# A change to a kernel

A Trainium2 kernel in raw Bass. Each change is traced through the code before it is run; then its result is given, and at the end why.

## The inputs

From the reference program:

~~~python
D_MODEL = 1024
BATCH = 1
SEQ = 1024
DEPTH = 1
MEM_LEN = 256
EPS = 1e-6
CONV_WIDTH = 3
A_WIDTH = D_MODEL // 2
HEAD_DIM = 64
ATTN_WIDTH = D_MODEL // 2
N_Q_HEADS = ATTN_WIDTH // HEAD_DIM
N_KV_HEADS = N_Q_HEADS // 4
KV_WIDTH = N_KV_HEADS * HEAD_DIM
WINDOW = 128
BLOCK = 128
ROPE_THETA = 500000.0
ROT_DIM = HEAD_DIM // 4
MEM_HEADS = 4
MEM_HEAD_DIM = D_MODEL // 8
MEM_WIDTH = MEM_HEADS * MEM_HEAD_DIM
N_BRANCHES = 3
IN_SIZES = (A_WIDTH, A_WIDTH, A_WIDTH, A_WIDTH,
            ATTN_WIDTH, KV_WIDTH, KV_WIDTH, ATTN_WIDTH,
            MEM_WIDTH, MEM_WIDTH,
            N_BRANCHES * D_MODEL)
IN_WIDTH = sum(IN_SIZES)
kernel_name = "hybrid_gated_conv_swa_memxattn_block"
_drawn_inputs = setup_inputs
def setup_inputs(seed: int = 0) -> dict:
    key = jax.random.key(seed)
    ks = jax.random.split(key, 14)
    f32 = jnp.float32
    nrm = lambda k, shape, fan_in: jax.random.normal(k, shape, f32) * (fan_in ** -0.5)
    gain = lambda k, shape: 1.0 + 0.05 * jax.random.normal(k, shape, f32)
    return {
        "x": jax.random.normal(ks[0], (BATCH, SEQ, D_MODEL), f32),
        "mem": jax.random.normal(ks[1], (BATCH, MEM_LEN, D_MODEL), f32),
        "g_pre": gain(ks[2], (DEPTH, D_MODEL)),
        "w_in": nrm(ks[3], (DEPTH, D_MODEL, IN_WIDTH), D_MODEL),
        "w_conv": nrm(ks[4], (DEPTH, CONV_WIDTH, A_WIDTH), CONV_WIDTH),
        "attn_sink": 0.5 * jax.random.normal(ks[5], (DEPTH, N_Q_HEADS), f32),
        "g_mem": gain(ks[6], (DEPTH, D_MODEL)),
        "w_mem_kv": nrm(ks[7], (DEPTH, D_MODEL, 2 * MEM_WIDTH), D_MODEL),
        "w_up_a": nrm(ks[8], (DEPTH, A_WIDTH, D_MODEL), A_WIDTH),
        "w_up_b": nrm(ks[9], (DEPTH, ATTN_WIDTH, D_MODEL), ATTN_WIDTH),
        "w_up_m": nrm(ks[10], (DEPTH, MEM_WIDTH, D_MODEL), MEM_WIDTH),
        "w_out": nrm(ks[11], (DEPTH, D_MODEL, D_MODEL), D_MODEL),
        "g_post": gain(ks[12], (DEPTH, D_MODEL)),
    }
def setup_inputs(seed=0):
    import zlib
    import numpy as np
    out = dict(_drawn_inputs(seed))
    spreads = {}
    factors = {'attn_sink': 64.0, 'g_mem': 8.0, 'w_up_b': 5.012}
    for name, (base, spread) in spreads.items():
        noise = np.random.default_rng([zlib.crc32(name.encode()), seed]).standard_normal(out[name].shape)
        drawn = base * np.exp(spread * noise) if base else spread * noise
        out[name] = __import__('jax').numpy.asarray(drawn.astype(out[name].dtype))
    for name, factor in factors.items():
        out[name] = (out[name] * factor).astype(out[name].dtype)
    return out
~~~

## The kernel

This version passes the check below. Parts that the changes do not touch are left out, as marked.

~~~python
from contextlib import ExitStack, contextmanager
import numpy as np
import concourse.bass as bass
from concourse import mybir
P = 128
D = 1024
SEQ = 1024
KC = D // P
NB = SEQ // P
HALF = 512
AW = D // 2
AC = AW // P
HEAD = 64
GROUP = 4
HEADS = 8
MEM = 256
MHEADS = 4
WIN = 3 * P
EPS = 1e-6
ROPE_THETA = 500000.0
ROT = HEAD // 4
F32 = mybir.dt.float32
F32R = mybir.dt.float32r
ALU = mybir.AluOpType
ACT = mybir.ActivationFunctionType
AX = mybir.AxisListType
T_QKV = 0
T_CONV = T_QKV + 2 + AC
T_MA = T_CONV + 4 * AC
T_ZB = T_MA + 2 * KC
T_MQ = T_ZB + AC
T_MEM = T_MQ + AC
T_MB = T_MEM + 2 * MHEADS
T_ZM = T_MB + 2 * KC
T_MM = T_ZM + AC
T_OUT = T_MM + 2 * KC
Q0, K0, V0, QZ0, P0, PT0, VW0, SIG0, AREA_A = 0, 4096, 5120, 6144, 7168, 8704, 10240, 11008, 12288
MK0, MV0, MX0, MNH0, MNL0 = 4096, 5120, 6144, 8192, 10240
MP0, MPT0, MPH0, MQZ0 = 6144, 7168, 8192, 9216
GP0, TO0 = 8192, 9216
QRAW0, SWAP0, COS0, SIN0, ROT0, VT0 = 0, 1024, 2048, 3072, 4096, 5120
CU0, CS0, TA0 = 2048, 6144, 7168
def await_count(eng, sem, count):
    if not (isinstance(count, int) and count == 0):
        eng.wait_ge(sem, count)
class Chain:
    def __init__(self, eng, sem):
        self.eng, self.sem, self.base, self.inside, self.turn = eng, sem, 0, 0, None
    def link(self, ins):
        self.inside += 1
        ins.then_inc(self.sem, 1)
        at = self.base + self.inside
        if self.turn is not None:
            i, first, per = self.turn
            at = (i - first) * per + at if first else i * per + at
        self.eng.wait_ge(self.sem, at)
    @contextmanager
    def loop(self, first, end, per):
        self.base, self.inside = self.base + self.inside, 0
        with self.eng.Fori(first, end) as i:
            self.turn = (i, first, per)
            yield i
        assert self.inside == per, (self.inside, per)
        self.base, self.inside, self.turn = self.base + per * (end - first), 0, None
def hybrid_layer(nc, x, mem, w8, wup, wmem, wout, g_pre, g_mem, g_post, w_conv, sink,
                 cos, sin, mask, ident_in, out):
    ctx = ExitStack()
    with ctx:
        def sb(name, shape, dt=F32):
            return ctx.enter_context(nc.sbuf_tensor(name, shape, dt))
        def psum(name, shape):
            return ctx.enter_context(nc.psum_tensor(name, shape, F32))
        def sem(name):
            return ctx.enter_context(nc.semaphore(name))
        h_hi = sb("h_hi", [P, KC, SEQ], F32R)
        h_lo = sb("h_lo", [P, KC, SEQ], F32R)
        y_hi = sb("y_hi", [P, AC, SEQ], F32R)
        y_lo = sb("y_lo", [P, AC, SEQ], F32R)
        area_m = sb("area_m", [P, KC * SEQ])
        raw = sb("raw", [P, 2, D])
        w_hi = sb("w_hi", [P, 2, D], F32R)
        w_lo = sb("w_lo", [P, 2, D], F32R)
        with nc.sbuf_tensor("area_a", [P, AREA_A], F32) as area_a:
            pass
        area_r = sb("area_r", [P, AREA_A], F32R)
        maskb = sb("maskb", [P, 5 * P])
        ident = sb("ident", [P, P])
        gpre = sb("gpre", [P, KC])
        gmem = sb("gmem", [P, KC])
        wconv = sb("wconv", [P, 3, AC])
        sinkb = sb("sinkb", [P, HEADS])
        st = sb("st", [P, 12, 8])
        merged = area_m[:, :].rearrange("p (k s) -> p k s", k=KC)
        qT = area_a[:, Q0:K0].rearrange("p (c s) -> p c s", c=AC)
        kT = area_a[:, K0:K0 + SEQ]
        vtok = area_a[:, V0:V0 + SEQ].rearrange("p (b d) -> p b d", b=NB)
        qz = area_a[:, QZ0:QZ0 + 2 * GROUP * P].rearrange("p (g h q) -> p g h q", g=2, h=GROUP)
        probs = area_a[:, P0:P0 + GROUP * WIN].rearrange("p (h k) -> p h k", h=GROUP)
        probsT = area_a[:, PT0:PT0 + 3 * GROUP * P].rearrange("p (j h q) -> p j h q", j=3, h=GROUP)
        vwin = area_a[:, VW0:VW0 + 3 * 2 * P].rearrange("p (j g d) -> p j g d", j=3, g=2)
        sig = area_a[:, SIG0:SIG0 + SEQ]
        conv_c = area_m[:, CS0:CS0 + SEQ]
        conv_cu = area_m[:, CU0:CU0 + SEQ + 2]
        conv_t = area_m[:, TA0:TA0 + SEQ]
        q_raw = area_m[:, QRAW0:QRAW0 + SEQ]
        q_swap = area_m[:, SWAP0:SWAP0 + SEQ]
        cosb = area_m[:, COS0:COS0 + SEQ]
        sinb = area_m[:, SIN0:SIN0 + SEQ]
        rot_t = area_m[:, ROT0:ROT0 + SEQ]
# ... lines 110 to 127 left out
        sa = psum("sa", [P, 3, HALF])
# ... lines 129 to 141 left out
        var_made, root_made, xs_made = sem("var_made"), sem("root_made"), sem("xs_made")
        x_turned, h_hi_made, h_made = sem("x_turned"), sem("h_hi_made"), sem("h_made")
        hi_made, lo_made = sem("hi_made"), sem("lo_made")
        tile_done = sem("tile_done")
        up_half_done = sem("up_half_done")
        drained = [sem(f"drained{p}") for p in range(2)]
        swapped, roped = sem("swapped"), sem("roped")
        v_turned, v_made = sem("v_turned"), sem("v_made")
        sig_made, y_made, y_hi_made, y_ready = sem("sig_made"), sem("y_made"), sem("y_hi_made"), sem("y_ready")
        q_staged, v_staged = sem("q_staged"), sem("v_staged")
        scored, masked, nm_ready, exped = sem("scored"), sem("masked"), sem("nm_ready"), sem("exped")
        p_ready, turned, pt_act, pt_dve = sem("p_ready"), sem("turned"), sem("pt_act"), sem("pt_dve")
        pv_done, o_taken = sem("pv_done"), sem("o_taken")
        memx_ready, mem_turned, mn_made = sem("memx_ready"), sem("mem_turned"), sem("mn_made")
        mq_staged, mscored, mnm_ready, mexped = sem("mq_staged"), sem("mscored"), sem("mnm_ready"), sem("mexped")
        mp_ready, mturned, merged_done = sem("mp_ready"), sem("mturned"), sem("merged_done")
        wo_hi_made, wo_lo_made = sem("wo_hi_made"), sem("wo_lo_made")
        mb_hi_made, mb_lo_made = sem("mb_hi_made"), sem("mb_lo_made")
        out_half_done = sem("out_half_done")
# ... lines 161 to 164 left out
        def _(sp):
            for b in range(NB):
                sp.dma_start(area_m[:, b * D:(b + 1) * D], x[b * P:(b + 1) * P, :]).then_inc(x_landed[b], 16)
                if b == 1:
                    sp.dma_start(ident[:, :], ident_in).then_inc(ident_landed, 16)
# ... lines 170 to 182 left out
            def merge_loads(sp, i, t0, w8_0, up0):
                sp.wait_ge(lo_made, 2 * i + (t0 - 1))
                sp.dma_start(raw[:, 0, :], w8[i + w8_0]).then_inc(raw_landed[0], 16)
                sp.wait_ge(lo_made, 2 * i + t0)
                sp.dma_start(raw[:, 1, 0:AW], wup[i + up0]).then_inc(raw_landed[1], 16)
# ... lines 188 to 219 left out
            with sp.Fori(0, NB // 2 - 1) as i:
                for p in range(2):
                    sp.wait_ge(out_ready, 2 * i + (p + 1))
                    sp.dma_start(out[bass.ds((2 * i + p) * P, P), :], tout[:, p, :]).then_inc(stored[p], 16)
                    sp.dma_start(raw[:, p, :], x[bass.ds((2 * i + (p + 2)) * P, P), :]).then_inc(xres_landed[p], 16)
            sp.wait_ge(out_ready, NB - 1)
            sp.dma_start(out[SEQ - 2 * P:SEQ - P, :], tout[:, 0, :]).then_inc(stored[0], 16)
# ... lines 227 to 233 left out
        def _(pool):
            def low_part(p, nth, width=D):
                pool.wait_ge(hi_made, nth)
                nc.gpsimd.tensor_tensor(w_lo[:, p, 0:width], raw[:, p, 0:width], w_hi[:, p, 0:width].bitcast(F32),
                                        ALU.subtract).then_inc(lo_made, 1)
            low_part(0, 1)
            pool.wait_ge(x_turned, 8)
# ... lines 241 to 250 left out
        def _(pe):
            def product(t_half, p, chunks, src_hi, src_lo, nth, first=0, last=None, ready=None):
                last = 2 * chunks if last is None else last
                if first == 0:
                    await_count(pe, drained[p], t_half)
                for step in range(first, last):
                    half, k = divmod(step, chunks)
# ... lines 258 to 269 left out
                    elif k == chunks - 1 and chunks == AC:
                        mm.then_inc(up_half_done, 1)
            def from_h(i, t0, q=0, first=0, last=None, ready=None):
                product((t0 + q) // 2 + i, q % 2, KC, h_hi, h_lo, 2 * i + (t0 + q + 1),
                        first, last, ready)
            def from_y(i, t0, first=0, last=None):
                product(t0 // 2 + i, 1, AC, y_hi, y_lo, 2 * i + (t0 + 2), first, last)
            spare = [sa[:, 0, :], sa[:, 1, :], sa[:, 2, :], pv[:, :]]
            def turn_x(n):
                half, k = divmod(n, KC)
                if k == 0:
                    pe.wait_ge(xs_made, 2 * half + 2)
                if n >= 4:
                    pe.wait_ge(h_made, n - 3)
                for b in range(4):
                    src = area_m[:, (4 * half + b) * D + k * P:(4 * half + b) * D + (k + 1) * P]
                    mm = pe.transpose(spare[n % 4][:, b * P:(b + 1) * P], src, ident[:, :])
                mm.then_inc(x_turned, 1)
            def turn_then_wait(step):
                if step % KC == 0:
                    for n in range(step, step + 4):
                        turn_x(n)
                elif step % KC <= 4:
                    turn_x(step + 3)
                pe.wait_ge(h_made, step + 1)
            pe.wait_ge(ident_landed, 32)
            for q in range(2 + AC):
                p = q % 2
                from_h(0, T_QKV, q, ready=turn_then_wait if q == 0 else None)
                if q == 2:
                    pe.wait_ge(drained[1], 1)
                    for n in range(2):
                        for b in range(4):
                            mm = pe.transpose(sa[:, n, b * P:(b + 1) * P],
                                              vT[:, (4 * n + b) * P:(4 * n + b + 1) * P], ident[:, :])
                        mm.then_inc(v_turned, 1)
            def conv_tile(j, q):
                product(2 * j + (T_CONV + q) // 2, q % 2, KC, h_hi, h_lo, 4 * j + (T_CONV + q + 1))
            with pe.Fori(0, AC - 1) as j:
                for q in range(4):
                    conv_tile(j, q)
            def scores(i, g, window):
                if g == 0:
                    pe.wait_ge(q_staged, i + 1)
                for h in range(GROUP):
                    b = h % 2
                    if h < 2:
                        await_count(pe, pt_dve, 2 * i + g)
                        await_count(pe, pt_act, 4 * i + 2 * g)
                        pe.wait_ge(v_made, 2)
                    else:
                        pe.wait_ge(masked, 8 * i + (4 * g + h - 1))
                    pe.matmul(sa[:, b, 0:WIN], qz[:, g, h, :], window, start=True, stop=True).then_inc(scored, 1)
            def turn_probs(i, g):
                pe.wait_ge(p_ready, 2 * i + (g + 1))
                for j, bank in enumerate((2, 0, 1)):
                    for h in range(GROUP):
                        mm = pe.transpose(sa[:, bank, h * P:(h + 1) * P], probs[:, h, j * P:(j + 1) * P], ident[:, :])
                    mm.then_inc(turned, 1)
            def values(i, g):
                if g == 0:
                    pe.wait_ge(v_staged, i + 1)
                    await_count(pe, o_taken, i)
                for j in range(3):
                    if j == 1:
                        pe.wait_ge(pt_dve, 2 * i + (g + 1))
                    else:
                        pe.wait_ge(pt_act, 4 * i + (2 * g + 1 + j // 2))
                    mm = pe.matmul(pv[:, :], vwin[:, j, g, :], probsT[:, j, :, :].rearrange("p h q -> p (h q)"),
                                   start=(g == 0 and j == 0), stop=(g == 1 and j == 2))
                mm.then_inc(pv_done, 1)
            def merge_a(i, window, first=False):
                if not first:
                    scores(i, 0, window)
                    values(i - 1, 1)
                from_h(i, T_MA, 0, 0, 10)
                turn_probs(i, 0)
                from_h(i, T_MA, 0, 10, 12)
                scores(i, 1, window)
                values(i, 0)
                from_h(i, T_MA, 0, 12)
                if first:
                    pe.wait_ge(y_ready, AC)
                from_y(i, T_MA, 0, 6)
                turn_probs(i, 1)
                from_y(i, T_MA, 6)
            for q in range(3):
                conv_tile(AC - 1, q)
            scores(0, 0, kT[:, 0:WIN])
            conv_tile(AC - 1, 3)
            merge_a(0, kT[:, 0:WIN], first=True)
            with pe.Fori(1, NB - 1) as i:
                merge_a(i, kT[:, bass.ds((i - 1) * P, WIN)])
            merge_a(NB - 1, kT[:, SEQ - WIN:SEQ])
            values(NB - 1, 1)
            with pe.Fori(0, AC // 2) as i:
                for q in range(2):
                    from_h(i, T_ZB, q)
            for q in range(AC):
                from_h(0, T_MQ, q)
                if q == 1:
                    pe.wait_ge(memx_ready, 1)
                    for n in range(4):
# ... lines 373 to 437 left out
            with pe.Fori(0, KC) as i:
                from_h(i, T_MM)
                pe.wait_ge(y_ready, 3 * AC)
                from_y(i, T_MM)
            def out_block(i, p, first=False, last=False):
                b_no = 2 * i + p
                pe.wait_ge(drained[p], T_OUT // 2 + i)
# ... lines 445 to 468 left out
        def _(act):
            def split_next(p, t_half, nth):
                act.wait_ge(raw_landed[p], 16 * t_half + 16)
                nc.scalar.activation(w_hi[:, p, :], raw[:, p, :], ACT.Copy).then_inc(hi_made, 1)
            def after_tile(t0, per, i, p):
                act.wait_ge(tile_done, per * i + (t0 + 1))
                split_next(p, (per // 2) * i + (t0 + 2) // 2, per * i + (t0 + 3))
            act.wait_ge(st_cleared, 1)
            nc.scalar.activation(st[:, 11, 0:1], st[:, 10, 0:1], ACT.Sqrt)
            def high_of_h(n):
                half, k = divmod(n, KC)
                bank = [sa[:, 0, :], sa[:, 1, :], sa[:, 2, :], pv[:, :]][n % 4]
                act.wait_ge(x_turned, n + 1)
                nc.scalar.activation(h_hi[:, k, half * HALF:(half + 1) * HALF], bank, ACT.Identity,
                                     scale=gpre[:, k:k + 1]).then_inc(h_hi_made, 1)
            def square_sum(b):
                act.wait_ge(x_landed[b], 16)
                nc.scalar.activation(area_a[:, b * D:(b + 1) * D], area_m[:, b * D:(b + 1) * D],
                                     ACT.Square, accum_out=st[:, 0, b:b + 1]).then_inc(ssq_act, 1)
            def roots(pair):
                cols = slice(2 * pair, 2 * pair + 2)
                act.wait_ge(var_made, pair + 1)
                nc.scalar.activation(st[:, 2, cols], st[:, 1, cols], ACT.Sqrt).then_inc(root_made, 1)
# ... lines 492 to 511 left out
            for q in range(2 + AC):
# ... lines 513 to 516 left out
                else:
                    n = q if q == 0 else q - 1
                    if n:
                        act.wait_ge(roped, n)
                    else:
                        act.wait_ge(rope_landed, 48)
# ... lines 523 to 527 left out
                                      q_raw[row + half_rot:row + ROT, :]).then_inc(swapped, 16)
                        act.dma_start(q_swap[row + half_rot:row + ROT, :],
                                      q_raw[row:row + half_rot, :]).then_inc(swapped, 16)
                split_next(p, (q + 2) // 2, q + 3)
                if q == 2:
                    for n in range(2):
                        act.wait_ge(v_turned, n + 1)
                        nc.scalar.copy(vtok[:, 4 * n:4 * n + 4, :],
                                       sa[:, n, :].rearrange("p (b d) -> p b d", b=4)).then_inc(v_made, 1)
            def conv_tiles(j):
                act.wait_ge(tile_done, 4 * j + (T_CONV + 1))
                act.wait_ge(drained[1], 2 * j + T_CONV // 2)
                nc.scalar.copy(conv_c, pm[:, 0, :]).then_inc(drained[0], 1)
                split_next(0, 2 * j + (T_CONV + 2) // 2, 4 * j + (T_CONV + 3))
                after_tile(T_CONV + 1, 4, j, 1)
                after_tile(T_CONV + 2, 4, j, 0)
            def conv_z(j):
                act.wait_ge(tile_done, 4 * j + (T_CONV + 4))
                act.wait_ge(drained[1], 2 * j + (T_CONV // 2 + 1))
                nc.scalar.activation(sig, pm[:, 1, :], ACT.Sigmoid).then_inc(sig_made, 1)
                split_next(1, 2 * j + (T_CONV + 5) // 2, 4 * j + (T_CONV + 6))
                act.wait_ge(y_made, j + 1)
                nc.scalar.activation(y_hi[:, j, :], sig, ACT.Copy).then_inc(y_hi_made, 1)
            with act.Fori(0, AC - 1) as j:
                conv_tiles(j)
                conv_z(j)
            def exps(i, g):
                act.wait_ge(nm_ready, 2 * i + (g + 1))
                nc.scalar.activation(st[:, 4, 4:8], st[:, 4, 0:4], ACT.Exp)
                for h in range(GROUP):
                    ins = nc.scalar.activation(probs[:, h, :], probs[:, h, :], ACT.Exp,
                                               bias=st[:, 3, h:h + 1], accum_out=st[:, 5, h:h + 1])
                ins.then_inc(exped, 1)
            def take_probs(i, g):
                await_count(act, pv_done, 2 * i + g)
                for n, (j, bank) in enumerate(((0, 2), (2, 1))):
                    act.wait_ge(turned, 6 * i + (3 * g + j + 1))
                    nc.scalar.copy(probsT[:, j, :, :],
                                   sa[:, bank, :].rearrange("p (h q) -> p h q", h=GROUP)).then_inc(pt_act, 1)
            def merge_a(i):
                take_probs(i, 0)
                exps(i, 1)
                act.wait_ge(tile_done, 2 * i + (T_MA + 1))
                act.wait_ge(drained[1], i + T_MA // 2)
                nc.scalar.activation(sig, pm[:, 0, :], ACT.Sigmoid).then_inc(drained[0], 1)
                split_next(0, i + (T_MA + 2) // 2, 2 * i + (T_MA + 3))
                take_probs(i, 1)
                act.wait_ge(tile_done, 2 * i + (T_MA + 2))
                split_next(1, i + (T_MA + 2) // 2, 2 * i + (T_MA + 4))
            conv_tiles(AC - 1)
            exps(0, 0)
            conv_z(AC - 1)
            act.wait_ge(y_ready, AC)
            merge_a(0)
            with act.Fori(1, NB) as i:
                exps(i, 0)
                merge_a(i)
            def gated(i, q, t0, n0):
                p = q
                act.wait_ge(tile_done, 2 * i + (t0 + q + 1))
                act.wait_ge(y_ready, 2 * i + (n0 + q))
                nc.scalar.activation(sig, pm[:, p, :], ACT.Sigmoid).then_inc(sig_made, 1)
                split_next(p, i + (t0 + q + 2) // 2, 2 * i + (t0 + q + 3))
                act.wait_ge(y_made, 2 * i + (n0 + q + 1))
                nc.scalar.activation(y_hi[:, 2 * i + q, :], sig, ACT.Copy).then_inc(y_hi_made, 1)
            act.wait_ge(drained[1], T_ZB // 2)
            with act.Fori(0, AC // 2) as i:
                for q in range(2):
                    gated(i, q, T_ZB, AC)
# ... lines 597 to 609 left out
            with act.Fori(0, KC) as i:
                act.wait_ge(mnm_ready, i + 1)
                for h in range(MHEADS):
                    ins = nc.scalar.activation(mprobs[:, h, :], sa[:, h // 2, (h % 2) * MEM:(h % 2 + 1) * MEM],
                                               ACT.Exp, bias=st[:, 3, h:h + 1], scale=float(P) ** -0.5,
                                               accum_out=st[:, 5, h:h + 1])
                ins.then_inc(mexped, 1)
                act.wait_ge(tile_done, 2 * i + (T_MB + 1))
                nc.scalar.activation(sig, pm[:, 0, :], ACT.Sigmoid).then_inc(drained[0], 1)
# ... lines 619 to 621 left out
                nc.scalar.copy(mprobsT[:, 0, :, :],
                               sa[:, 0, :].rearrange("p (h q) -> p h q", h=MHEADS)).then_inc(pt_act, 1)
                act.wait_ge(tile_done, 2 * i + (T_MB + 2))
                split_next(1, i + (T_MB + 2) // 2, 2 * i + (T_MB + 4))
            act.wait_ge(merged_done, KC)
            with act.Fori(0, AC // 2) as i:
                for q in range(2):
                    gated(i, q, T_ZM, 2 * AC)
            def gate_m(i, more):
                act.wait_ge(tile_done, 2 * i + (T_MM + 1))
                act.wait_ge(merged_done, i + KC)
                nc.scalar.activation(sig, pm[:, 0, :], ACT.Sigmoid).then_inc(drained[0], 1)
                if more:
                    split_next(0, i + (T_MM + 2) // 2, 2 * i + (T_MM + 3))
                    act.wait_ge(tile_done, 2 * i + (T_MM + 2))
                    split_next(1, i + (T_MM + 2) // 2, 2 * i + (T_MM + 4))
# ... lines 638 to 641 left out
            def wout_high(steps):
                for n in steps:
                    act.wait_ge(wout_landed[n // KC], 16)
                    nc.scalar.activation(wo_hi[:, n * HALF:(n + 1) * HALF], wout_raw[:, n * HALF:(n + 1) * HALF],
                                         ACT.Copy).then_inc(wo_hi_made, 1)
            def merged_high(p, at, k0=0, k1=KC):
                dst = mb_hi[:, (p * KC + k0) * P:(p * KC + k1) * P].rearrange("p (k q) -> p k q", k=k1 - k0)
                nc.scalar.activation(dst, merged[:, k0:k1, at], ACT.Copy).then_inc(mb_hi_made, 1)
            merged_high(0, slice(0, P), 0, KC - 1)
            wout_high(range(2))
# ... lines 652 to 655 left out
            merged_high(1, slice(P, 2 * P))
            def out_block(i, p, more, last=False):
                if last:
                    act.wait_ge(out_half_done, 1)
# ... lines 660 to 680 left out
        def _(dve):
            chain = Chain(dve, dve_chain)
            link = chain.link
            def inv_root(var, root, r, t):
                link(nc.vector.reciprocal(r, root))
                link(nc.vector.tensor_tensor(t, r, r, ALU.mult))
                link(nc.vector.tensor_tensor(t, t, var, ALU.mult))
                link(nc.vector.tensor_scalar(t, t, -0.5, 1.5, ALU.mult, ALU.add))
                link(nc.vector.tensor_tensor(r, r, t, ALU.mult))
            nc.vector.memset(st[:, :, :], 0.0).then_inc(st_cleared, 1)
            dve.wait_ge(st_cleared, 1)
            def scale_pair(pair):
                cols = slice(2 * pair, 2 * pair + 2)
                dve.wait_ge(ssq_act, 2 * pair + 2)
                nc.vector.tensor_scalar(st[:, 1, cols], st[:, 0, cols], 1.0 / D, EPS, ALU.mult,
                                        ALU.add).then_inc(var_made, 1)
                dve.wait_ge(var_made, pair + 1)
                dve.wait_ge(root_made, pair + 1)
                inv_root(st[:, 1, cols], st[:, 2, cols], st[:, 9, cols], st[:, 10, cols])
                for b in range(2 * pair, 2 * pair + 2):
                    ins = nc.vector.tensor_scalar(area_m[:, b * D:(b + 1) * D], area_m[:, b * D:(b + 1) * D],
                                                  st[:, 9, b:b + 1], None, ALU.mult)
                ins.then_inc(xs_made, 1)
            scale_pair(0)
            scale_pair(1)
            dve.wait_ge(ident_landed, 32)
            for n in range(2 * KC):
# ... lines 708 to 715 left out
                nc.vector.scalar_tensor_tensor(out=h_lo[:, k, cols], in0=bank, scalar=gpre[:, k:k + 1],
                                               in1=h_hi[:, k, cols].bitcast(F32), op0=ALU.mult,
                                               op1=ALU.subtract).then_inc(h_made, 1)
            dve.wait_ge(rope_landed, 48)
            for n in range(1 + AC):
                dst = kT if n == 0 else qT[:, n - 1, :]
                dve.wait_ge(drained[0 if n == 0 else (n + 1) % 2], 1 if n == 0 else (n + 1) // 2 + 1)
                link(nc.vector.tensor_tensor(dst, q_raw, cosb, ALU.mult))
                dve.wait_ge(swapped, 64 * (n + 1))
                link(nc.vector.tensor_tensor(rot_t, q_swap, sinb, ALU.mult))
                nc.vector.tensor_tensor(dst, dst, rot_t, ALU.add).then_inc(roped, 1)
            dve.wait_ge(small_landed, 64)
            nc.vector.memset(conv_cu[:, 0:1], 0.0)
            link(nc.vector.memset(conv_cu[:, SEQ + 1:SEQ + 2], 0.0))
            def tap_weight(j, tap):
                return wconv[:, tap, j:j + 1] if isinstance(j, int) else wconv[:, tap, bass.ds(j, 1)]
            def conv_tiles(j):
                dve.wait_ge(tile_done, 4 * j + (T_CONV + 2))
                dve.wait_ge(drained[0], 2 * j + (T_CONV // 2 + 1))
                nc.vector.tensor_tensor(conv_cu[:, 1:SEQ + 1], pm[:, 1, :], conv_c, ALU.mult).then_inc(drained[1], 1)
                dve.wait_ge(drained[1], 2 * j + (T_CONV // 2 + 1))
                link(nc.vector.tensor_scalar(conv_t, conv_cu[:, 0:SEQ], tap_weight(j, 0), None, ALU.mult))
                for tap in (1, 2):
                    link(nc.vector.scalar_tensor_tensor(out=conv_t, in0=conv_cu[:, tap:tap + SEQ],
                                                        scalar=tap_weight(j, tap), in1=conv_t,
                                                        op0=ALU.mult, op1=ALU.add))
                dve.wait_ge(tile_done, 4 * j + (T_CONV + 3))
                nc.vector.tensor_tensor(conv_t, pm[:, 0, :], conv_t, ALU.mult).then_inc(drained[0], 1)
            def conv_z(j):
                dve.wait_ge(sig_made, j + 1)
                dve.wait_ge(drained[0], 2 * j + (T_CONV // 2 + 2))
                nc.vector.tensor_tensor(sig, pm[:, 1, :], sig, ALU.mult).then_inc(drained[1], 1)
                dve.wait_ge(drained[1], 2 * j + (T_CONV // 2 + 2))
                nc.vector.tensor_tensor(sig, conv_t, sig, ALU.mult).then_inc(y_made, 1)
                dve.wait_ge(y_hi_made, j + 1)
                nc.vector.tensor_tensor(y_lo[:, j, :], sig, y_hi[:, j, :].bitcast(F32),
                                        ALU.subtract).then_inc(y_ready, 1)
                dve.wait_ge(y_ready, j + 1)
            with chain.loop(0, AC - 1, 3) as j:
                conv_tiles(j)
                conv_z(j)
            nc.vector.memset(qz[HEAD:P, 0, :, :], 0.0)
            nc.vector.memset(qz[0:HEAD, 1, :, :], 0.0)
            nc.vector.memset(vwin[:, :, 0, HEAD:P], 0.0)
            link(nc.vector.memset(vwin[:, :, 1, 0:HEAD], 0.0))
            def stage_q(at):
                link(nc.vector.tensor_copy(qz[0:HEAD, 0, :, :], qT[0:HEAD, :, at]))
                nc.vector.tensor_copy(qz[HEAD:P, 1, :, :], qT[HEAD:P, :, at]).then_inc(q_staged, 1)
            def softmax_head(i, g, mask_at):
                for h in range(GROUP):
                    dve.wait_ge(scored, 8 * i + (4 * g + h + 1))
                    nc.vector.memset(st[:, 11, GROUP * g + h:GROUP * g + h + 1], 0.0)
                    nc.vector.tensor_tensor_reduce(
                        out=probs[:, h, :], in0=sa[:, h % 2, 0:WIN], in1=maskb[:, mask_at:mask_at + WIN],
                        scale=float(HEAD) ** -0.5, scalar=-3.0e38, op0=ALU.add, op1=ALU.max,
                        accum_out=st[:, 0, h:h + 1]).then_inc(masked, 1)
                dve.wait_ge(masked, 8 * i + (4 * g + 4))
                sinks = sinkb[:, GROUP * g:GROUP * g + GROUP]
                link(nc.vector.tensor_tensor(st[:, 1, 0:4], st[:, 0, 0:4], sinks, ALU.max))
                link(nc.vector.tensor_scalar(st[:, 3, 0:4], st[:, 1, 0:4], -1.0, None, ALU.mult))
                nc.vector.tensor_tensor(st[:, 4, 0:4], sinks, st[:, 3, 0:4], ALU.add).then_inc(nm_ready, 1)
            def softmax_tail(i, g):
                dve.wait_ge(exped, 2 * i + (g + 1))
                link(nc.vector.tensor_tensor(st[:, 5, 4:8], st[:, 5, 0:4], st[:, 4, 4:8], ALU.add))
                link(nc.vector.reciprocal(st[:, 6, 0:4], st[:, 5, 4:8]))
                for h in range(GROUP):
                    ins = nc.vector.tensor_scalar(probs[:, h, :], probs[:, h, :], st[:, 6, h:h + 1], None, ALU.mult)
                ins.then_inc(p_ready, 1)
            def take_probs(i, g):
                dve.wait_ge(turned, 6 * i + (3 * g + 2))
                await_count(dve, pv_done, 2 * i + g)
                nc.vector.tensor_copy(probsT[:, 1, :, :],
                                      sa[:, 0, :].rearrange("p (h q) -> p h q", h=GROUP)).then_inc(pt_dve, 1)
            def take_output(i, at):
                dve.wait_ge(pv_done, 2 * i + 2)
                nc.vector.tensor_copy(qT[:, :, at], pv[:, :].rearrange("p (c q) -> p c q", c=AC)).then_inc(o_taken, 1)
            def merge_a(i, window, mask_at, before, after):
                if before is not None:
                    take_output(i - 1, before)
                link(nc.vector.tensor_copy(vwin[:, :, 0, 0:HEAD], vtok[:, window, 0:HEAD]))
                nc.vector.tensor_copy(vwin[:, :, 1, HEAD:P], vtok[:, window, HEAD:P]).then_inc(v_staged, 1)
                softmax_tail(i, 0)
                take_probs(i, 0)
                softmax_head(i, 1, mask_at)
                softmax_tail(i, 1)
                if after is not None:
                    stage_q(after)
                take_probs(i, 1)
            def gate_up_a(i):
                dve.wait_ge(tile_done, 2 * i + (T_MA + 2))
                dve.wait_ge(drained[0], i + (T_MA // 2 + 1))
                at = i if isinstance(i, int) else bass.ds(i, 1)
                nc.vector.tensor_tensor(merged[:, at, :], sig, pm[:, 1, :], ALU.mult).then_inc(drained[1], 1)
            LINKS_A = 10
            dve.wait_ge(v_made, 2)
            stage_q(slice(0, P))
            conv_tiles(AC - 1)
            softmax_head(0, 0, 2 * P)
            conv_z(AC - 1)
            merge_a(0, slice(0, 3), 2 * P, None, slice(P, 2 * P))
            with chain.loop(1, NB - 1, LINKS_A) as i:
                softmax_head(i, 0, P)
                gate_up_a(i - 1)
                merge_a(i, bass.ds(i - 1, 3), P, bass.ds((i - 1) * P, P), bass.ds((i + 1) * P, P))
            softmax_head(NB - 1, 0, 0)
            gate_up_a(NB - 2)
            merge_a(NB - 1, slice(NB - 3, NB), 0, slice((NB - 2) * P, (NB - 1) * P), None)
            take_output(NB - 1, slice((NB - 1) * P, SEQ))
            gate_up_a(NB - 1)
            dve.wait_ge(o_taken, NB)
            def gated(i, q, t0, n0):
                p = q
                dve.wait_ge(sig_made, 2 * i + (n0 + q + 1))
                nc.vector.tensor_tensor(sig, pm[:, p, :], sig, ALU.mult).then_inc(drained[p], 1)
                dve.wait_ge(drained[p], i + ((t0 + q) // 2 + 1))
                at = bass.ds(2 * i + q, 1)
                nc.vector.tensor_tensor(sig, qT[:, at, :], sig, ALU.mult).then_inc(y_made, 1)
                dve.wait_ge(y_hi_made, 2 * i + (n0 + q + 1))
                nc.vector.tensor_tensor(y_lo[:, at, :], sig, y_hi[:, at, :].bitcast(F32),
                                        ALU.subtract).then_inc(y_ready, 1)
                dve.wait_ge(y_ready, 2 * i + (n0 + q + 1))
            with dve.Fori(0, AC // 2) as i:
# ... lines 838 to 848 left out
            for b in range(2):
                ins = nc.vector.tensor_scalar(memx[:, b, :], memx[:, b, :], st[:, 9, b:b + 1], None, ALU.mult)
            ins.then_inc(memx_ready, 1)
            def take_mq(q):
                dve.wait_ge(tile_done, T_MQ + q + 1)
                nc.vector.tensor_copy(qT[:, q, :], pm[:, q % 2, :]).then_inc(drained[q % 2], 1)
            take_mq(0)
            take_mq(1)
            for n in range(4):
                dve.wait_ge(mem_turned, n + 1)
                bank = [sa[:, 0, :], sa[:, 1, :], sa[:, 2, :], pv[:, :]][n]
                for kk in range(2):
                    k, part = 2 * n + kk, bank[:, kk * MEM:(kk + 1) * MEM]
                    link(nc.vector.tensor_scalar(mn_hi[:, k, :], part, gmem[:, k:k + 1], None, ALU.mult))
                    ins = nc.vector.scalar_tensor_tensor(out=mn_lo[:, k, :], in0=part, scalar=gmem[:, k:k + 1],
                                                         in1=mn_hi[:, k, :].bitcast(F32), op0=ALU.mult,
                                                         op1=ALU.subtract)
                ins.then_inc(mn_made, 1)
            def memory_low(n):
                width = AW if n == T_MB + 1 - T_MEM else D
                dve.wait_ge(lo_made, T_MEM + n)
                dve.wait_ge(hi_made, T_MEM + n + 1)
                nc.vector.tensor_tensor(w_lo[:, n % 2, 0:width], raw[:, n % 2, 0:width],
                                        w_hi[:, n % 2, 0:width].bitcast(F32), ALU.subtract).then_inc(lo_made, 1)
            take_mq(2)
            memory_low(0)
# ... lines 875 to 879 left out
            dve.wait_ge(tile_done, T_MB)
            def stage_mq(at):
                nc.vector.tensor_copy(mqz, qT[:, :, at]).then_inc(mq_staged, 1)
            def merge_in(i, t0, n0):
                dve.wait_ge(tile_done, 2 * i + (t0 + 2))
                dve.wait_ge(drained[0], i + (t0 // 2 + 1))
                nc.vector.tensor_tensor(sig, sig, pm[:, 1, :], ALU.mult).then_inc(drained[1], 1)
                dve.wait_ge(drained[1], i + (t0 // 2 + 1))
                at = i if isinstance(i, int) else bass.ds(i, 1)
                nc.vector.tensor_tensor(merged[:, at, :], merged[:, at, :], sig, ALU.add).then_inc(merged_done, 1)
            def merge_b(i, here, after):
                for b in range(2):
                    dve.wait_ge(mscored, 2 * i + (b + 1))
# ... lines 893 to 900 left out
                for h in range(MHEADS):
                    ins = nc.vector.tensor_scalar(mprobs[:, h, :], mprobs[:, h, :], st[:, 6, h:h + 1], None, ALU.mult)
                ins.then_inc(mp_ready, 1)
                dve.wait_ge(mturned, 2 * i + 2)
                dve.wait_ge(pv_done, i + 2 * NB)
                nc.vector.tensor_copy(mprobsT[:, 1, :, :],
                                      sa[:, 1, :].rearrange("p (h q) -> p h q", h=MHEADS)).then_inc(pt_dve, 1)
                merge_in(i, T_MB, 0)
                dve.wait_ge(pv_done, i + (2 * NB + 1))
                nc.vector.tensor_copy(qT[:, :, here], pv[:, :].rearrange("p (h q) -> p h q", h=MHEADS)).then_inc(o_taken, 1)
            LINKS_B = 3
            stage_mq(slice(0, P))
# ... lines 913 to 923 left out
            def wout_low(steps):
                for n in steps:
                    dve.wait_ge(wo_hi_made, n + 1)
                    nc.vector.tensor_tensor(wo_lo[:, n * HALF:(n + 1) * HALF], wout_raw[:, n * HALF:(n + 1) * HALF],
                                            wo_hi[:, n * HALF:(n + 1) * HALF].bitcast(F32),
                                            ALU.subtract).then_inc(wo_lo_made, 1)
            def merged_low(p, at, nth, k0=0, k1=KC):
                cols = slice((p * KC + k0) * P, (p * KC + k1) * P)
                dve.wait_ge(mb_hi_made, nth)
                nc.vector.tensor_tensor(mb_lo[:, cols].rearrange("p (k q) -> p k q", k=k1 - k0), merged[:, k0:k1, at],
                                        mb_hi[:, cols].bitcast(F32).rearrange("p (k q) -> p k q", k=k1 - k0),
                                        ALU.subtract).then_inc(mb_lo_made, 1)
            def last_merge(half):
                cols = slice(half * HALF, (half + 1) * HALF)
                if half == 0:
                    dve.wait_ge(up_half_done, 3 * KC)
                    link(nc.vector.tensor_tensor(sig[:, cols], sig[:, cols], pm[:, 1, cols], ALU.mult))
                else:
                    dve.wait_ge(tile_done, T_OUT)
                    nc.vector.tensor_tensor(sig[:, cols], sig[:, cols], pm[:, 1, cols], ALU.mult).then_inc(drained[1], 1)
                    dve.wait_ge(drained[1], T_OUT // 2)
                nc.vector.tensor_tensor(merged[:, KC - 1, cols], merged[:, KC - 1, cols], sig[:, cols],
                                        ALU.add).then_inc(merged_done, 1)
# ... lines 947 to 955 left out
            dve.wait_ge(gpost_landed, 16)
            def out_block(i, p, more, last=False):
                halves = [slice(0, HALF), slice(HALF, D)] if last else [slice(0, D)]
                def times_g(cols):
                    return nc.vector.tensor_tensor(tout[:, p, cols], pm[:, p, cols], gpostb[:, cols], ALU.mult)
                await_count(dve, stored[p], 16 * i)
                var, root, r, t = (st[:, n, p:p + 1] for n in (7, 8, 9, 10))
                total = st[:, 6, p:p + 1]
# ... lines 964 to 989 left out
def _units(np_, w, order):
    rows = w.shape[0]
    u = w.reshape(rows // P, P, w.shape[1] // P, P)[:, :, order, :]
    return np_.ascontiguousarray(u.transpose(2, 1, 0, 3)).reshape(len(order), P, rows)
# ... lines 994 to 1006 left out
    return cos, sin, strip, np.eye(P, dtype=np.float32)
def kernel(x, mem, g_pre, w_in, w_conv, attn_sink, g_mem, w_mem_kv, w_up_a, w_up_b, w_up_m, w_out, g_post):
# ... lines 1009 to 1030 left out
    def columns(g):
        return np.ascontiguousarray(np.asarray(g)[0].reshape(-1, P).T)
# ... lines 1033 to 1041 left out
    ins = [nc.dram_tensor(f"in_{n}", a.shape, F32, kind="ExternalInput").ap() for n, a in arrays.items()]
    out = nc.dram_tensor("out_0", (SEQ, D), F32, kind="ExternalOutput").ap()
# ... lines 1044 to 1047 left out
~~~

## The check

Each version is built for the chip and then run in the instruction-level simulator with its race detector on. The run must end, and the outputs must be finite and agree with the reference within bounds. A version can fail by a data race, a semaphore race, a deadlock, NaN or inf, wrong values, a read of memory that it has not written, or a refusal by the build. The simulator fills memory that was never written with NaN and refuses most reads of bytes that still belong to an earlier tile.

## Change 1, to the kernel above

~~~diff
--- before.py
+++ after.py
@@ -34,12 +34,13 @@
 T_ZM = T_MB + 2 * KC
 T_MM = T_ZM + AC
 T_OUT = T_MM + 2 * KC
-Q0, K0, V0, QZ0, P0, PT0, VW0, SIG0, AREA_A = 0, 4096, 5120, 6144, 7168, 8704, 10240, 11008, 12288
+Q0, K0, V0, QZ0, P0, PT0, VW0, SIG0, KH0, AREA_A = 0, 4096, 5120, 6144, 7168, 8704, 10240, 11008, 12032, 13056
 MK0, MV0, MX0, MNH0, MNL0 = 4096, 5120, 6144, 8192, 10240
 MP0, MPT0, MPH0, MQZ0 = 6144, 7168, 8192, 9216
 GP0, TO0 = 8192, 9216
 QRAW0, SWAP0, COS0, SIN0, ROT0, VT0 = 0, 1024, 2048, 3072, 4096, 5120
-CU0, CS0, TA0 = 2048, 6144, 7168
+CU0, TA0, CS0 = 2048, 4096, 5120
+QL0, KW0, KH1 = 6144, 6656, 7168
 def await_count(eng, sem, count):
     if not (isinstance(count, int) and count == 0):
         eng.wait_ge(sem, count)
@@ -76,13 +77,15 @@
         h_lo = sb("h_lo", [P, KC, SEQ], F32R)
         y_hi = sb("y_hi", [P, AC, SEQ], F32R)
         y_lo = sb("y_lo", [P, AC, SEQ], F32R)
-        area_m = sb("area_m", [P, KC * SEQ])
+        def two_names(name, shape):
+            with nc.sbuf_tensor(name, shape, F32) as as_f32:
+                pass
+            return as_f32, sb(name + "_r", shape, F32R)
+        area_m, area_mr = two_names("area_m", [P, KC * SEQ])
         raw = sb("raw", [P, 2, D])
         w_hi = sb("w_hi", [P, 2, D], F32R)
         w_lo = sb("w_lo", [P, 2, D], F32R)
-        with nc.sbuf_tensor("area_a", [P, AREA_A], F32) as area_a:
-            pass
-        area_r = sb("area_r", [P, AREA_A], F32R)
+        area_a, area_r = two_names("area_a", [P, AREA_A])
         maskb = sb("maskb", [P, 5 * P])
         ident = sb("ident", [P, P])
         gpre = sb("gpre", [P, KC])
@@ -94,7 +97,13 @@
         qT = area_a[:, Q0:K0].rearrange("p (c s) -> p c s", c=AC)
         kT = area_a[:, K0:K0 + SEQ]
         vtok = area_a[:, V0:V0 + SEQ].rearrange("p (b d) -> p b d", b=NB)
-        qz = area_a[:, QZ0:QZ0 + 2 * GROUP * P].rearrange("p (g h q) -> p g h q", g=2, h=GROUP)
+        q_stack = area_r[:, QZ0:QZ0 + 2 * GROUP * P].rearrange("p (g h q) -> p g h q", g=2, h=GROUP)
+        q_stack_f32 = q_stack.bitcast(F32)
+        q_low = area_m[:, QL0:QL0 + GROUP * P].rearrange("p (h q) -> p h q", h=GROUP)
+        k_hi = [area_r[:, KH0:KH0 + SEQ], area_mr[:, KH1:KH1 + SEQ]]
+        k_hi_f32 = [k.bitcast(F32) for k in k_hi]
+        k_lo = area_r[:, K0:K0 + SEQ]
+        k_lo_window = area_mr[:, KW0:KW0 + WIN]
         probs = area_a[:, P0:P0 + GROUP * WIN].rearrange("p (h k) -> p h k", h=GROUP)
         probsT = area_a[:, PT0:PT0 + 3 * GROUP * P].rearrange("p (j h q) -> p j h q", j=3, h=GROUP)
         vwin = area_a[:, VW0:VW0 + 3 * 2 * P].rearrange("p (j g d) -> p j g d", j=3, g=2)
@@ -148,6 +157,8 @@
         swapped, roped = sem("swapped"), sem("roped")
         v_turned, v_made = sem("v_turned"), sem("v_made")
         sig_made, y_made, y_hi_made, y_ready = sem("sig_made"), sem("y_made"), sem("y_hi_made"), sem("y_ready")
+        k_split, k_doubled = sem("k_split"), sem("k_doubled")
+        q_moved = sem("q_moved")
         q_staged, v_staged = sem("q_staged"), sem("v_staged")
         scored, masked, nm_ready, exped = sem("scored"), sem("masked"), sem("nm_ready"), sem("exped")
         p_ready, turned, pt_act, pt_dve = sem("p_ready"), sem("turned"), sem("pt_act"), sem("pt_dve")
@@ -310,7 +321,9 @@
                     conv_tile(j, q)
             def scores(i, g, window):
                 if g == 0:
-                    pe.wait_ge(q_staged, i + 1)
+                    pe.wait_ge(q_moved, 32 * i + 32)
+                own = slice(g * HEAD, (g + 1) * HEAD)
+                low = k_lo[own, window] if isinstance(window, slice) else k_lo_window[own, :]
                 for h in range(GROUP):
                     b = h % 2
                     if h < 2:
@@ -319,7 +332,9 @@
                         pe.wait_ge(v_made, 2)
                     else:
                         pe.wait_ge(masked, 8 * i + (4 * g + h - 1))
-                    pe.matmul(sa[:, b, 0:WIN], qz[:, g, h, :], window, start=True, stop=True).then_inc(scored, 1)
+                    pe.matmul(sa[:, b, 0:WIN], q_stack[:, g, h, :], k_hi[g][:, window], start=True, stop=False)
+                    pe.matmul(sa[:, b, 0:WIN], q_stack[own, g, h, :], low,
+                              start=False, stop=True).then_inc(scored, 1)
             def turn_probs(i, g):
                 pe.wait_ge(p_ready, 2 * i + (g + 1))
                 for j, bank in enumerate((2, 0, 1)):
@@ -355,12 +370,13 @@
                 from_y(i, T_MA, 6)
             for q in range(3):
                 conv_tile(AC - 1, q)
-            scores(0, 0, kT[:, 0:WIN])
+            pe.wait_ge(k_doubled, 32)
+            scores(0, 0, slice(0, WIN))
             conv_tile(AC - 1, 3)
-            merge_a(0, kT[:, 0:WIN], first=True)
+            merge_a(0, slice(0, WIN), first=True)
             with pe.Fori(1, NB - 1) as i:
-                merge_a(i, kT[:, bass.ds((i - 1) * P, WIN)])
-            merge_a(NB - 1, kT[:, SEQ - WIN:SEQ])
+                merge_a(i, bass.ds((i - 1) * P, WIN))
+            merge_a(NB - 1, slice(SEQ - WIN, SEQ))
             values(NB - 1, 1)
             with pe.Fori(0, AC // 2) as i:
                 for q in range(2):
@@ -534,6 +550,10 @@
                         act.wait_ge(v_turned, n + 1)
                         nc.scalar.copy(vtok[:, 4 * n:4 * n + 4, :],
                                        sa[:, n, :].rearrange("p (b d) -> p b d", b=4)).then_inc(v_made, 1)
+                    act.wait_ge(k_split, 1)
+                    for g in range(2):
+                        own, other = slice(g * HEAD, (g + 1) * HEAD), slice((1 - g) * HEAD, (2 - g) * HEAD)
+                        act.dma_start(k_hi_f32[g][other, :], k_hi_f32[g][own, :]).then_inc(k_doubled, 16)
             def conv_tiles(j):
                 act.wait_ge(tile_done, 4 * j + (T_CONV + 1))
                 act.wait_ge(drained[1], 2 * j + T_CONV // 2)
@@ -564,24 +584,34 @@
                     act.wait_ge(turned, 6 * i + (3 * g + j + 1))
                     nc.scalar.copy(probsT[:, j, :, :],
                                    sa[:, bank, :].rearrange("p (h q) -> p h q", h=GROUP)).then_inc(pt_act, 1)
-            def merge_a(i):
+            def move_q(i):
+                act.wait_ge(q_staged, i + 1)
+                for g in range(2):
+                    own, other = slice(g * HEAD, (g + 1) * HEAD), slice((1 - g) * HEAD, (2 - g) * HEAD)
+                    act.dma_start(q_stack_f32[other, g, :, :], q_low[own, :, :]).then_inc(q_moved, 16)
+            def merge_a(i, more=True):
                 take_probs(i, 0)
                 exps(i, 1)
                 act.wait_ge(tile_done, 2 * i + (T_MA + 1))
                 act.wait_ge(drained[1], i + T_MA // 2)
                 nc.scalar.activation(sig, pm[:, 0, :], ACT.Sigmoid).then_inc(drained[0], 1)
                 split_next(0, i + (T_MA + 2) // 2, 2 * i + (T_MA + 3))
+                if more:
+                    move_q(i + 1)
                 take_probs(i, 1)
                 act.wait_ge(tile_done, 2 * i + (T_MA + 2))
                 split_next(1, i + (T_MA + 2) // 2, 2 * i + (T_MA + 4))
+            move_q(0)
             conv_tiles(AC - 1)
             exps(0, 0)
             conv_z(AC - 1)
             act.wait_ge(y_ready, AC)
             merge_a(0)
-            with act.Fori(1, NB) as i:
+            with act.Fori(1, NB - 1) as i:
                 exps(i, 0)
                 merge_a(i)
+            exps(NB - 1, 0)
+            merge_a(NB - 1, more=False)
             def gated(i, q, t0, n0):
                 p = q
                 act.wait_ge(tile_done, 2 * i + (t0 + q + 1))
@@ -724,6 +754,14 @@
                 dve.wait_ge(swapped, 64 * (n + 1))
                 link(nc.vector.tensor_tensor(rot_t, q_swap, sinb, ALU.mult))
                 nc.vector.tensor_tensor(dst, dst, rot_t, ALU.add).then_inc(roped, 1)
+                if n == 0:
+                    dve.wait_ge(roped, 1)
+                    for g in range(2):
+                        own = slice(g * HEAD, (g + 1) * HEAD)
+                        link(nc.vector.tensor_copy(k_hi[g][own, :], kT[own, :]))
+                        ins = nc.vector.tensor_tensor(k_lo[own, :], kT[own, :], k_hi_f32[g][own, :], ALU.subtract)
+                    ins.then_inc(k_split, 1)
+            dve.wait_ge(roped, 1 + AC)
             dve.wait_ge(small_landed, 64)
             nc.vector.memset(conv_cu[:, 0:1], 0.0)
             link(nc.vector.memset(conv_cu[:, SEQ + 1:SEQ + 2], 0.0))
@@ -754,13 +792,20 @@
             with chain.loop(0, AC - 1, 3) as j:
                 conv_tiles(j)
                 conv_z(j)
-            nc.vector.memset(qz[HEAD:P, 0, :, :], 0.0)
-            nc.vector.memset(qz[0:HEAD, 1, :, :], 0.0)
             nc.vector.memset(vwin[:, :, 0, HEAD:P], 0.0)
             link(nc.vector.memset(vwin[:, :, 1, 0:HEAD], 0.0))
-            def stage_q(at):
-                link(nc.vector.tensor_copy(qz[0:HEAD, 0, :, :], qT[0:HEAD, :, at]))
-                nc.vector.tensor_copy(qz[HEAD:P, 1, :, :], qT[HEAD:P, :, at]).then_inc(q_staged, 1)
+            def stage_q(i, at, window=None):
+                await_count(dve, q_moved, 32 * i)
+                own = [slice(g * HEAD, (g + 1) * HEAD) for g in range(2)]
+                if window is not None:
+                    nc.vector.tensor_copy(k_lo_window, k_lo[:, window].bitcast(F32))
+                for g in range(2):
+                    ins = nc.vector.tensor_copy(q_stack[own[g], g, :, :], qT[own[g], :, at])
+                link(ins)
+                for g in range(2):
+                    ins = nc.vector.tensor_tensor(q_low[own[g], :, :], qT[own[g], :, at],
+                                                  q_stack_f32[own[g], g, :, :], ALU.subtract)
+                ins.then_inc(q_staged, 1)
             def softmax_head(i, g, mask_at):
                 for h in range(GROUP):
                     dve.wait_ge(scored, 8 * i + (4 * g + h + 1))
@@ -789,7 +834,7 @@
             def take_output(i, at):
                 dve.wait_ge(pv_done, 2 * i + 2)
                 nc.vector.tensor_copy(qT[:, :, at], pv[:, :].rearrange("p (c q) -> p c q", c=AC)).then_inc(o_taken, 1)
-            def merge_a(i, window, mask_at, before, after):
+            def merge_a(i, window, mask_at, before, after, after_window=None):
                 if before is not None:
                     take_output(i - 1, before)
                 link(nc.vector.tensor_copy(vwin[:, :, 0, 0:HEAD], vtok[:, window, 0:HEAD]))
@@ -799,7 +844,7 @@
                 softmax_head(i, 1, mask_at)
                 softmax_tail(i, 1)
                 if after is not None:
-                    stage_q(after)
+                    stage_q(i + 1, after, after_window)
                 take_probs(i, 1)
             def gate_up_a(i):
                 dve.wait_ge(tile_done, 2 * i + (T_MA + 2))
@@ -808,15 +853,19 @@
                 nc.vector.tensor_tensor(merged[:, at, :], sig, pm[:, 1, :], ALU.mult).then_inc(drained[1], 1)
             LINKS_A = 10
             dve.wait_ge(v_made, 2)
-            stage_q(slice(0, P))
+            stage_q(0, slice(0, P))
             conv_tiles(AC - 1)
             softmax_head(0, 0, 2 * P)
             conv_z(AC - 1)
-            merge_a(0, slice(0, 3), 2 * P, None, slice(P, 2 * P))
-            with chain.loop(1, NB - 1, LINKS_A) as i:
+            merge_a(0, slice(0, 3), 2 * P, None, slice(P, 2 * P), slice(0, WIN))
+            with chain.loop(1, NB - 2, LINKS_A) as i:
                 softmax_head(i, 0, P)
                 gate_up_a(i - 1)
-                merge_a(i, bass.ds(i - 1, 3), P, bass.ds((i - 1) * P, P), bass.ds((i + 1) * P, P))
+                merge_a(i, bass.ds(i - 1, 3), P, bass.ds((i - 1) * P, P), bass.ds((i + 1) * P, P),
+                        bass.ds(i * P, WIN))
+            softmax_head(NB - 2, 0, P)
+            gate_up_a(NB - 3)
+            merge_a(NB - 2, slice(NB - 3, NB), P, slice((NB - 3) * P, (NB - 2) * P), slice((NB - 1) * P, SEQ))
             softmax_head(NB - 1, 0, 0)
             gate_up_a(NB - 2)
             merge_a(NB - 1, slice(NB - 3, NB), 0, slice((NB - 2) * P, (NB - 1) * P), None)
~~~

### Trace

**Step 1, hunks in order.** (a) Constants: `AREA_A` 12288 to 13056, new `KH0` 12032, `QL0` 6144, `KW0` 6656, `KH1` 7168; `conv_t` moves to 4096 and `conv_c` to 5120. (b) `two_names` gives `area_m` and `area_a` each an F32 and an F32R name. (c) Views `q_stack`, `q_low`, `k_hi`, `k_lo`, `k_lo_window` replace `qz`. (d) Semaphores `k_split`, `k_doubled`, `q_moved`. (e) PE: `scores` waits on `q_moved` and issues two matmuls per head into `sa[:, b]`. (f) PE callers pass slices and wait `k_doubled` 32. (g) ACT: DMAs double k_hi. (h) ACT: `move_q`, last trip peeled. (i) DVE: K split after its rope, wait `roped` 5. (j) DVE: `qz` memsets removed, `stage_q` rewritten. (k) DVE: `merge_a` gains `after_window`; loop ends at `NB - 2`, trip 6 peeled.

**Step 2, space.** The sum is close, so bytes per partition:
- h_hi and h_lo 65536, y_hi and y_lo 32768, area_m 32768
- raw, w_hi, w_lo 24576, together 155648
- area_a 13056 × 4 = 52224, giving 207872
- maskb 2560, ident 512, gpre 32, gmem 32, wconv 48, sinkb 32, st 384, giving 211472

The Trainium skill's SBUF page leaves about 208 KiB, about 212,800 bytes, after the descriptor scratch. About 1,300 bytes remain. Lines 110 to 127 are left out; a further allocation there cannot be counted. In `two_names` the first allocation is released before the second of equal size, as the old area_a lines did, so the second name takes the same place.

**Step 3, overlaps in area_a.** `SIG0` spans 11008 to 12032 and `KH0` 12032 to 13056, so they only touch. `k_lo` is the bytes of `kT`. The subtract reads `kT[own, :]` and writes the same elements in place after `link` has waited for the copy into k_hi. Among the printed lines, scores was kT's only reader after rope, and it now reads `k_lo`.

**Step 4, overlaps in area_m.** conv_cu is 2048 to 3074, conv_t 4096 to 5120 (the old `rot_t`), conv_c 5120 to 6144 (the old vT). Could the conv_cu memset hit cosb while rope reads it? `dve.wait_ge(roped, 1 + AC)` waits for 5, and the loop makes exactly 5 increments. Could conv_c overwrite vT before PE turns it? ACT itself passed `act.wait_ge(v_turned, n + 1)` for n = 1 at q == 2, before any `conv_tiles`.

`KH1` is x block 7's place. DVE reaches the split only after its 16 `h_made` steps, which need x turned.

**Step 5, merged against the new residents.** `merged[:, 6, :]` is 6144 to 7168, which is q_low and k_lo_window. `gate_up_a(6)` runs after `softmax_head(7, 0)`, whose `scored` wait follows PE's `q_moved` wait for 256, so the last DMA has read q_low. The last user of k_lo_window is `scores(6, 1)`, since trip 7 passes a plain slice; `softmax_head(6, 1)` has waited for it. `merged[:, 7, :]` is KH1: `gate_up_a(7)` comes after `merge_a(7)`, which waits `scored` 64. merged 0 to 5 cover only finished conv and rope buffers.

**Step 6, k path.** DVE: link copy g=0, subtract g=0, link copy g=1, subtract g=1 with `k_split`. ACT waits `k_split` 1 and issues two 64-partition DMAs, F32 view to F32 view, each adding 16 to `k_doubled`; PE waits 32, the full count of both. The subtract for g=0 carries no increment, but the Trainium skill's TensorE page calls VectorE's queue strict FIFO, and a later DVE instruction signals after it. Deadlock? K's rope needs only `drained` and `swapped` 64, both produced in ACT's q = 0 work, so `k_split` is due before ACT stands at q == 2.

**Step 7, q path by trips.**
- i = 0: `stage_q(0)` has no wait (count 0), then `q_staged` 1; `move_q(0)` brings `q_moved` to 32; `scores(0, 0)` waits 32.
- i = 1: `merge_a(0)` calls `stage_q(1, ...)`, waits `q_moved` 32, `q_staged` 2; ACT `move_q(1)` waits 2; PE waits 64.
- i = 4: stage waits 128, `q_staged` 5, PE waits 160.
- i = 7: staged from the peeled trip 6, waits 224, `q_staged` 8; `merge_a(6)` on ACT is the loop's last trip (`Fori(1, NB - 1)`); PE waits 256. ACT's trip 7 has `more=False`.

The next pair of DMAs is issued only after the previous 32 is seen by DVE, so partial counts cannot meet a wait. Is q_stack overwritten while PE reads? `stage_q(i + 1)` follows `softmax_head(i, 1)`, which waits `scored` 8i + 8, placed on the second matmul. The DMA into the other half follows `q_staged`, later still. Every row that lost its memset gets its data from the DMA before PE's wait clears.

**Step 8, windows.** `scores(1)` reads k_hi 0 to 384, and `stage_q(1)` copies k_lo window 0 to 384. Loop i = 5 stages trip 6 at 640 to 1024; PE's (6 − 1) × 128 = 640 agrees. Trip 7 uses 640 to 1024 directly.

**Step 9, deadlock in the merge phase.** ACT sits in `move_q(i + 1)` before `take_probs(i, 1)`. DVE's stage needs `exped` 2i + 2, issued earlier on ACT, and `scored` of g=1, which PE issues after `values(i - 1, 1)` and `turn_probs(i, 0)`, both served by earlier ACT work. PE's `turn_probs(i, 1)` needs `p_ready`, raised before `stage_q`. No circle forms. `move_q(0)` likewise needs `stage_q(0)`, which follows conv trips 0 to 2 and `v_made` 2.

**Step 10, chain counts.** Per DVE trip: softmax_head 2 + 2, softmax_tail 2 + 2, vwin 1, stage_q 1, total 10 = `LINKS_A`. The loop covers 1 to 5, base grows by 50, and trip 6 continues outside. The conv loop still has 3.

**Step 11, operands and arithmetic.** All DVE pairs start at the same partition (0 or 64), so the different-quadrant hang does not arise. Stationary and moving operands both start at `own`; N is 384, inside one bank. The first matmul has start, the second adds, and no second group opens in that bank. Are two row tiles writing one bank at once? The first uses all 128 rows, and the second's row group lies inside it. g=0 and g=1 are separated by the `p_ready` wait before the transposes.

The sum is q_hi·k_hi + q_lo·k_hi + q_hi·k_lo, missing only q_lo·k_lo, which is tiny. q_low reaches the F32R view without rounding, through an F32 bitcast DMA. Its rounding inside the matmul is far below the bounds; whether the builder objects to such a producer the Trainium skill does not say.

**Step 12, weighing.** No fault was found. The riskiest new access is the DMA-written other half of `q_stack`, closed by `pe.wait_ge(q_moved, 32 * i + 32)` together with `act.wait_ge(q_staged, i + 1)`. Residual risk lies in the margin of about 1,300 bytes and a builder rule on float32r producers. The forecast is that the version passes.

Verdict before the run: it passes the check (chance of passing: 76 in 100).

### Result

The version passed the check.

## Why change 1 passed

A near version read memory that it had not written, or went out of bounds:

~~~text
RuntimeError: Attempt to read data for sbuf tensor area_a (id: 15) accessed memory that's potentially conflicting with
  - area_a_r (line 71, 
~~~

From that version to this one:

~~~diff
--- before.py
+++ after.py
@@ -99,8 +99,8 @@
         vtok = area_a[:, V0:V0 + SEQ].rearrange("p (b d) -> p b d", b=NB)
         q_stack = area_r[:, QZ0:QZ0 + 2 * GROUP * P].rearrange("p (g h q) -> p g h q", g=2, h=GROUP)
-        q_stack_f32 = area_a[:, QZ0:QZ0 + 2 * GROUP * P].rearrange("p (g h q) -> p g h q", g=2, h=GROUP)
+        q_stack_f32 = q_stack.bitcast(F32)
         q_low = area_m[:, QL0:QL0 + GROUP * P].rearrange("p (h q) -> p h q", h=GROUP)
         k_hi = [area_r[:, KH0:KH0 + SEQ], area_mr[:, KH1:KH1 + SEQ]]
-        k_hi_f32 = [area_a[:, KH0:KH0 + SEQ], area_m[:, KH1:KH1 + SEQ]]
+        k_hi_f32 = [k.bitcast(F32) for k in k_hi]
         k_lo = area_r[:, K0:K0 + SEQ]
         k_lo_window = area_mr[:, KW0:KW0 + WIN]
@@ -799,5 +799,5 @@
                 own = [slice(g * HEAD, (g + 1) * HEAD) for g in range(2)]
                 if window is not None:
-                    nc.vector.tensor_copy(k_lo_window, kT[:, window])
+                    nc.vector.tensor_copy(k_lo_window, k_lo[:, window].bitcast(F32))
                 for g in range(2):
                     ins = nc.vector.tensor_copy(q_stack[own[g], g, :, :], qT[own[g], :, at])
~~~

The place most easily broken is a read of bytes under the other of the two names made by `two_names`. `k_hi`, `k_lo` and `q_stack` are written under the `area_r` or `area_mr` name. They are then read as F32, by the subtracts and DMAs and by the `k_lo_window` copy.

`k_hi_f32 = [k.bitcast(F32) for k in k_hi]`, `q_stack_f32 = q_stack.bitcast(F32)` and `k_lo[:, window].bitcast(F32)` keep each read on the name that wrote the bytes.

The near version read `area_a[:, KH0:KH0 + SEQ]`, `area_m[:, KH1:KH1 + SEQ]`, `area_a[:, QZ0:...]` and `kT[:, window]` instead. Its message names a read through `area_a` of memory conflicting with `area_a_r`, which fits the three that read through `area_a`. The pair is not fully named. The likely first one is the `k_hi_f32[0]` operand of the K subtract, which comes earliest in program order.

The rule is inferred from the message and the repair: the simulator refuses most reads under one tensor name of bytes last written under another. Reading `kT[own, :]` in the split stays legal, because rope wrote those rows as `area_a` and each half is read before `k_lo` overwrites it.

The addresses are identical and the `link` wait orders copy before subtract, so harm on a chip is unlikely; not run.

The trace in hindsight. Steps 3 to 8 reach the right conclusions on overlap, ordering and windows, but the name rule that the near version broke is not tested. Step 3 notes "`k_lo` is the bytes of `kT`" without asking which name wrote what a later read uses. Step 12 puts the riskiest access at `q_stack`'s moved half instead.

Step 6 is false in "needs only `drained` and `swapped` 64": DVE also waits `rope_landed` 48 before the rope loop.

Recounted and holding: about 1,300 bytes left among printed buffers, 10 links per trip, base growth of 50, waits 32, 128, 224 and 256, window 640 to 1024.

Steps 2 and 11 left two doubts, the unseen allocations and the float32r producer; the pass settles both for the build. Step 6's `swapped` and `drained` producers lie partly in left-out lines.

To carry over. When a change gives the same SBUF bytes two tensor names, follow each read back to its last write and check that both use the same name, with a bitcast of the written view where another dtype is needed.
